# A change to a kernel

A Trainium2 kernel in raw Bass. Each change is traced through the code before it is run; then its result is given, and at the end why.

## The inputs

From the reference program:

~~~python
D_MODEL = 1024
BATCH = 1
SEQ = 256
DEPTH = 2
DEC_BATCH = 1
DEC_SEQ = 256
PAST_LEN = 128
N_EVEN = (DEPTH + 1) // 2
N_ODD = DEPTH // 2
EPS = 1e-6
SSD_HEADS = 16
SSD_HEAD_DIM = 64
SSD_INNER = SSD_HEADS * SSD_HEAD_DIM
SSD_GROUPS = 2
SSD_HPG = SSD_HEADS // SSD_GROUPS
SSD_STATE = 128
SSD_CONV = 3
SSD_CHUNK = 128
SSD_CONV_DIM = SSD_INNER + 2 * SSD_GROUPS * SSD_STATE
MLA_HEADS = 8
MLA_Q_LORA = 256
MLA_KV_LORA = 128
MLA_NOPE = 128
MLA_ROPE = 64
MLA_V = 128
MLA_QBLOCK = 128
ROPE_THETA = 10000.0
EVEN_IN = SSD_INNER + SSD_CONV_DIM + 2 * SSD_HEADS + MLA_Q_LORA + MLA_KV_LORA + MLA_ROPE
EVEN_MIX = SSD_INNER + MLA_HEADS * MLA_V
GLA_HEADS = 4
GLA_KEY = D_MODEL // 2
GLA_VAL = D_MODEL
GLA_HK = GLA_KEY // GLA_HEADS
GLA_HV = GLA_VAL // GLA_HEADS
GLA_GATE_RANK = 16
GLA_GATE_NORM = 16.0
GLA_CHUNK = 64
ODD_IN = 2 * GLA_KEY + 2 * GLA_VAL + 2 * GLA_GATE_RANK
D_FF = 2816
FFN_CONV = 3
kernel_name = 'hybrid_ssd_mla_gla_encoder'
~~~

The reference program's inputs, by name, type and shape:

~~~text
x_prompt: float32 [1, 256, 1024]
x_sample: float32 [1, 256, 1024]
hyb_w_in: float32 [1, 1024, 3040]
ssd_conv_w: float32 [1, 3, 1536]
ssd_conv_b: float32 [1, 1536]
ssd_a_log: float32 [1, 2, 16]
ssd_dt_bias: float32 [1, 2, 16]
ssd_d: float32 [1, 16]
ssd_norm_w: float32 [1, 1024]
mla_q_norm_w: float32 [1, 256]
mla_w_qb: float32 [1, 256, 1536]
mla_kv_norm_w: float32 [1, 128]
mla_w_kvb: float32 [1, 128, 2048]
hyb_w_out: float32 [1, 2048, 1024]
gla_w_in: float32 [1, 1024, 3104]
gla_w_gk2: float32 [1, 2, 16, 512]
gla_b_gk: float32 [1, 2, 512]
gla_norm_w: float32 [1, 256]
gla_w_out: float32 [1, 1024, 1024]
ffn_w_in: float32 [2, 1024, 5632]
ffn_conv_w: float32 [2, 3, 5632]
ffn_conv_b: float32 [2, 5632]
ffn_w_out: float32 [2, 2816, 1024]
norm_w: float32 [2, 4, 1024]
~~~

## The kernel

This version passes the check below. Parts that the changes do not touch are left out, as marked.

~~~python
from contextlib import ExitStack
import concourse.bass as bass
import numpy as np
from concourse import mybir
F32, F32R = mybir.dt.float32, mybir.dt.float32r
ACT, ALU, AX = mybir.ActivationFunctionType, mybir.AluOpType, mybir.AxisListType
P = 128
D = 1024
KD = D // P
SEQ, NREQ = 256, 2
T = SEQ * NREQ
NBLK = T // P
EPS = 1e-6
HEADS, HDIM = 16, 64
GHEADS = 8
QLORA, NOPE, ROPE, MHEADS = 256, 128, 64, 8
QSCALE = float(NOPE + ROPE) ** -0.5
GLA_HEADS, CH = 4, 64
# ... lines 19 to 25 left out
BASE, BLOCKS, _at = {}, [], 0
for _n, _c, _k in STREAM:
    BASE[_n] = _at
    _at += _c
    BLOCKS += [(_n, _u // len(_k), sum(_k[:_u % len(_k)]), _k[_u % len(_k)]) for _u in range(_c)]
TOTAL = _at
# ... lines 32 to 35 left out
    slot, after, loads, split_at = [], [], [], {}
# ... lines 37 to 51 left out
SLOT, AFTER, LOADS, SPLIT_AT = _slots()
# ... lines 53 to 60 left out
_at = 0
for _n, _c in [("norm", 64), ("cw", 36), ("cb", 12), ("dtb", 1), ("alog", 1), ("dskip", 8), ("ssdn", 8), ("qn", 2),
               ("kvn", 1), ("bgk", 8), ("glan", 2), ("fw0", 132), ("fw1", 132), ("fb0", 44), ("fb1", 44), ("eps", 1)]:
# ... lines 64 to 71 stand in the diff
        sems = {}
        def sem(name):
            if name not in sems:
                sems[name] = ctx.enter_context(nc.semaphore(name))
            return sems[name]
        def sb(name, cols, dtype=F32, stack=ctx, parts=P):
            return stack.enter_context(nc.sbuf_tensor(name, [parts, cols], dtype))
# ... lines 79 to 99 left out
        ident = sb("ident", P)
        ones = sb("ones", SEQ)
# ... lines 102 to 115 left out
        with ExitStack() as s:
            zbuf = sb("zbuf", KD * T, F32, s)
            mq = sb("mq", 4 * T, F32, s)
            co_hi = sb("co_hi", MHEADS * T, F32R, s)
            co_lo = sb("co_lo", MHEADS * T, F32R, s)
            cosin = sb("cosin", 2 * T, F32, s)
            cst = sb("cst", NCONST - P, F32, s)
# ... lines 123 to 132 stand in the diff
            with ExitStack() as q:
                qn_hi = sb("qn_hi", 2 * T, F32R, q)
                qn_lo = sb("qn_lo", 2 * T, F32R, q)
# ... lines 136 to 141 left out
                vp0 = sb("vp0", NBLK * 2 * P, F32, q)
                prob0 = sb("prob0", 4 * SEQ, F32, q)
                probT = sb("probT", 4 * SEQ, F32, q)
                stat = sb("stat", 32, F32, q)
# ... lines 146 to 156 stand in the diff
            g_lo = sb("g_lo", FF * T, F32R, s)
            sb("to_kk0", 592, F32, s)
            for i in range(SLOTS, MORE_SLOTS):
# ... lines 160 to 162 left out
        with ExitStack() as s:
# ... lines 164 to 168 left out
            with ExitStack() as q:
                vtok = sb("vtok", NBLK * D, F32, q)
# ... lines 171 to 195 left out
        bank = [ctx.enter_context(nc.psum_tensor(f"bank{i}", [P, T], F32)) for i in range(8)]
        def ck(t, c, n=1):
            return t[:, bass.ds(c * T, n * T)]
# ... lines 199 to 202 left out
        def prm(name, c=0):
            return par[:, bass.ds(PCOLS[name] + c, 1)]
        def con(name, n=P):
            return cst[:, CCOLS[name] - P:CCOLS[name] - P + n]
        def req(ap):
            return ap.rearrange("p (r s) -> p r s", r=NREQ)
# ... lines 209 to 289 left out
        def pe_out(pe, k, a_of_block, first_by_chunk=None, first_beside=None, banks_free=None):
# ... lines 291 to 307 left out
            for r in range(NREQ):
                done = 0
# ... lines 310 to 362 left out
        def act_out(act, k, m_tile, between=None):
# ... lines 364 to 388 left out
            def deviation(r):
                act.wait_ge(sem("out_ss"), of("out_ss", k) + r + 1)
                nc.scalar.activation(small[:, 8 + 2 * r:10 + 2 * r], bank[7][:, 2 * r:2 * r + 2], ACT.Sqrt,
                                     bias=prm("eps"), scale=1.0 / D).then_inc(sem("out_sd"), 1)
# ... lines 393 to 454 left out
        def dve_res(dve, k, m_tile):
# ... lines 456 to 466 left out
            def add(r, i):
# ... lines 468 to 549 left out
        def act_fin(act, l):
            base = BASE[f"fin{l}"]
            for t in range(FF):
                for u in range(2):
# ... lines 554 to 556 left out
                    nc.scalar.activation(cbuf[u][:], ubuf[u][:], ACT.Identity, bias=prm(f"fb{l}", u * FF + t),
                                         scale=prm(f"fw{l}", 2 * FF + u * FF + t)).then_inc(sem("fin_mid"), 1)
# ... lines 559 to 568 left out
        def dve_fin(dve, l):
            base = BASE[f"fin{l}"]
            def low(t):
                dve.wait_ge(sem("fin_hi"), of("fin_hi", l) + t + 1)
                nc.vector.tensor_tensor(ck(g_lo, t), cbuf[3][:], ck(g_hi, t).bitcast(F32), ALU.subtract).then_inc(
                    sem("fin_lo"), 1)
            for t in range(FF):
# ... lines 576 to 590 left out
                nc.vector.tensor_tensor(cbuf[3][:], cbuf[2][:], cbuf[1][:], ALU.mult).then_inc(
                    sem("fin_prod"), 1)
            low(FF - 1)
        def pool_fin(pool, l):
            base = BASE[f"fin{l}"]
# ... lines 596 to 602 left out
            return bank[(4, 5)[j] if j < 2 else 6 + j % 2 if j >= 21 else (0, 1, 3)[(j - 2) % 3]]
        def pe_hin(pe):
            base = BASE["hin"]
# ... lines 606 to 612 stand in the diff
                    pe.wait_ge(sem("hin_u"), j - 2)
                product(pe, base + j, hbank(j)[:], xw_hi, xw_lo,
                        beside={1: lambda: pe_res_sums(pe, -1), 6: lambda: pe_res_spread(pe, -1)} if j == 3 else None)
# ... lines 616 to 622 left out
            for j in range(2 * SIDE, 24):
                block(j)
                if 0 <= j - TURN0 < NBLK:
                    pe_x_turn(pe, j - TURN0)
                if j == 21:
                    pe.wait_ge(sem("hin_u"), 21)
# ... lines 629 to 632 left out
        def act_hin(act):
            base = BASE["hin"]
            def conv(t, ft):
                for u in range(2):
                    c = 2 * t + u - 4
                    act.wait_ge(sem("hin_u"), 2 * t + u + 1)
                    if c >= 2:
                        act.wait_ge(sem("hin_silu"), c - 1)
                    nc.scalar.activation(cbuf[u][:], ubuf[u][:], ACT.Identity, bias=prm("cb", c),
                                         scale=prm("cw", 12 + c)).then_inc(sem("hin_mid"), 1)
                for u in range(2):
# ... lines 644 to 646 left out
                    nc.scalar.activation(ck(xbc, c), cbuf[u][:], ACT.Silu).then_inc(sem("hin_silu"), 1)
            def gate(j):
# ... lines 649 to 651 left out
                act.wait_ge(sem("hin_u"), j + 1)
# ... lines 653 to 655 left out
            act_res_rstd(act, -1, base + 2)
            act_dt(act)
# ... lines 658 to 666 stand in the diff
                gate(j)
                i = j - TURN0
                if 0 <= i < NBLK:
                    act.wait_ge(sem("xs_T"), 2 * i + 1)
                    nc.scalar.activation(xtok[0][:, i * T:(i + 1) * T], bank[4][:],
                                         ACT.Copy).then_inc(sem("xtok_act"), 1)
# ... lines 673 to 675 left out
        def dve_hin(dve):
            base = BASE["hin"]
            for j in range(4):
                dve.wait_ge(mm, base + j + 1)
                scaled(dve, ck(mq, j), hbank(j)).then_inc(sem("hin_u"), 1)
# ... lines 681 to 683 left out
            def conv(t, ft):
                for u in range(2):
# ... lines 686 to 689 left out
                    scaled(dve, ubuf[u][:], hbank(2 * t + u)).then_inc(sem("hin_u"), 1)
# ... lines 691 to 693 left out
            turns(dve, CONV0, SIDE, conv)
            dve_dt_by_token(dve)
# ... lines 696 to 701 stand in the diff
                if j < 2 * Z0 + 2:
                    dve.wait_ge(sem("hin_taps"), 22 + 2 * u)
                else:
                    dve.wait_ge(sem("hin_zsilu"), j - 17)
                scaled(dve, ubuf[u][:], hbank(j)).then_inc(sem("hin_u"), 1)
                if j < 2 * Z0 + 2:
# ... lines 708 to 734 stand in the diff
            nc.scalar.activation(cbuf[2][0:64, :], mq[0:64, 0:T], ACT.Abs,
                                 bias=prm("dtb")[0:64]).then_inc(sem("dt_act"), 1)
            act.wait_ge(sem("dt_act"), 1)
            nc.scalar.activation(cbuf[2][0:64, :], cbuf[2][0:64, :], ACT.Exp, scale=-1.0).then_inc(sem("dt_act"), 1)
            nc.scalar.activation(small[0:64, 0:1], prm("alog")[0:64], ACT.Exp).then_inc(sem("dt_act"), 1)
            act.wait_ge(sem("dt_act"), 3)
            nc.scalar.activation(cbuf[3][0:64, :], cbuf[2][0:64, :], ACT.Ln,
                                 bias=ones[0:64, 0:1]).then_inc(sem("dt_act"), 1)
# ... lines 743 to 748 stand in the diff
                sem("dt_dve"), 1)
        def dve_dt(dve):
            def step(ins):
                ins.then_inc(sem("dt_dve"), 1)
            def done(k):
                dve.wait_ge(sem("dt_dve"), k)
            dve.wait_ge(sem("dt_act"), 4)
            done(1)
            step(nc.vector.tensor_tensor(dt_f, dt_f, cbuf[3][0:64, :], ALU.add))
            done(2)
            step(nc.vector.tensor_scalar(dta_f, dt_f, small[0:64, 0:1], -1.0, ALU.mult, ALU.mult))
# ... lines 760 to 783 stand in the diff
        def pe_x_turn(pe, i):
            if i == 0:
                pe.wait_ge(sem("hin_silu"), 12)
# ... lines 787 to 792 stand in the diff
                                               ck(xbc, half * 4 + c)[:, i * P:(i + 1) * P], ident[:])
# ... lines 794 to 800 stand in the diff
                last = nc.tensor.matmul(bank[6][:, s * SEQ:(s + 1) * SEQ],
                                        ck(xbc, 8 + g)[:, r * SEQ + s * P:r * SEQ + (s + 1) * P],
# ... lines 803 to 836 stand in the diff
            def add_square(c):
                pool.wait_ge(sem("ssd_sq"), c + 1)
                if c % 4:
                    if c % 4 > 1:
                        pool.wait_ge(sem("ssd_acc"), group_adds(c) - 1)
                    acc = group_rstd[c // 4]
                    nc.gpsimd.tensor_tensor(acc[:], acc[:], sqbuf[c % 2][:], ALU.add).then_inc(sem("ssd_acc"), 1)
# ... lines 844 to 909 stand in the diff
                act.wait_ge(sem("ssd_acc"), group_adds(c - 2))
            nc.scalar.activation(group_rstd[c // 4][:] if c % 4 == 0 else sqbuf[c % 2][:], ck(zbuf, c),
                                 ACT.Square).then_inc(sem("ssd_sq"), 1)
        def act_ssd(act):
            def square(c):
                act_ssd_square(act, c)
            for n in range(3, HEADS):
# ... lines 917 to 921 left out
        def act_group_deviation(act):
            for g in range(2):
                act.wait_ge(sem("ssd_ss"), g + 1)
# ... lines 925 to 928 left out
        def dve_ssd_norm(dve, c):
            dve.wait_ge(sem("ssd_rs"), NBLK * (c // 4 + 1))
            nc.vector.tensor_tensor(ck(zbuf, c), ck(zbuf, c), group_rstd[c // 4][:], ALU.mult).then_inc(
                sem("ssd_n"), 1)
        def act_ssd_high(act, c):
            act.wait_ge(sem("ssd_n"), c + 1)
            nc.scalar.activation(ck(xw_hi, c), ck(zbuf, c), ACT.Copy, scale=prm("ssdn", c)).then_inc(
                sem("ssd_hi"), 1)
        def dve_ssd_low(dve, c):
            dve.wait_ge(sem("ssd_hi"), c + 1)
            nc.vector.scalar_tensor_tensor(out=ck(xw_lo, c), in0=ck(zbuf, c), scalar=prm("ssdn", c),
                                           in1=ck(xw_hi, c).bitcast(F32), op0=ALU.mult,
                                           op1=ALU.subtract).then_inc(sem("ssd_lo"), 1)
# ... lines 942 to 999 stand in the diff
        def dve_mla_rstd(dve, i):
            dve.wait_ge(sem("mla_sd"), i + 1)
            nc.vector.reciprocal(cbuf[2 + i][:], cbuf[2 + i][:]).then_inc(sem("mla_rs"), 1)
        def dve_mla_scale(dve):
            for i in range(3):
                dve.wait_ge(sem("mla_rs"), min(i, 1) + 1)
                nc.vector.tensor_tensor(ck(mq, 1 + i), ck(mq, 1 + i), cbuf[2 + min(i, 1)][:],
                                        ALU.mult).then_inc(sem("mla_n"), 1)
        def act_mla_prep(act):
            act.wait_ge(sem("mla_n"), 3)
            act.wait_ge(sem("ssd_y"), 8)
            for i in range(2):
                nc.scalar.activation(ck(qn_hi, i), ck(mq, 2 + i), ACT.Copy, scale=prm("qn", i)).then_inc(
                    sem("mla_hi"), 1)
            act.wait_ge(sem("ssd_y"), 12)
            nc.scalar.activation(ckv_hi[:], ck(mq, 1), ACT.Copy, scale=prm("kvn")).then_inc(sem("mla_hi"), 1)
        def dve_mla_low(dve):
            for i, (dst, src, w) in enumerate(((ck(qn_lo, 0), ck(qn_hi, 0), prm("qn", 0)),
                                               (ck(qn_lo, 1), ck(qn_hi, 1), prm("qn", 1)),
                                               (ckv_lo[:], ckv_hi[:], prm("kvn")))):
                dve.wait_ge(sem("mla_hi"), i + 1)
# ... lines 1021 to 1027 stand in the diff
            dve.wait_ge(sem("rope_in"), 16)
            dve.wait_ge(sem("mla_kr"), 1)
            for i in range(2):
                nc.vector.tensor_tensor(kr_part[i][:], bank[2 + i][:], cosin[:, i * T:(i + 1) * T],
                                        ALU.mult).then_inc(sem("mla_kd"), 1)
        def dve_mla_prep(dve):
            dve.wait_ge(sem("mla_kd"), 2)
            dve.wait_ge(sem("ssd_y"), 16)
            for u in range(2):
                on = slice(64 * u, 64 * u + 64)
                nc.vector.tensor_tensor(kre[u][on, :], kr_part[0][on, :], kr_part[1][on, :],
                                        ALU.add).then_inc(sem("mla_kd"), 1)
        MLA_FIRST = ("rope", "q0", "k0", "rot", "v0", "v1", "q1", "k1")
        MLA_PARTS = ("q0", "k0", "v0", "v1", "rope", "q1", "k1", "rot")
        def mla_part(i, part):
            return 8 * i + (MLA_PARTS if i else MLA_FIRST).index(part) + 1
        def pe_mla(pe):
# ... lines 1045 to 1076 left out
            def rope(i):
                if i:
                    pe.wait_ge(sem("mla_act"), made(i, 3))
                else:
                    pe.wait_ge(w_lo, base + 1)
                    pe.wait_ge(sem("mla_lo"), 3)
                    pe.wait_ge(sem("ssd_y"), 13)
# ... lines 1084 to 1091 left out
                nc.tensor.matmul(bank[4 if i else 3][:], con("rot"), ubuf[0][:], start=True,
                                 stop=True).then_inc(sem("mla_g"), 1)
# ... lines 1094 to 1156 left out
                    pe.wait_ge(sem("ssd_acc"), 6)
                    nc.tensor.matmul(bank[7][:], ones[:, 0:P], group_rstd[1][:], start=True, stop=True).then_inc(
                        sem("ssd_ss"), 1)
# ... lines 1160 to 1172 left out
        def act_mla(act):
# ... lines 1174 to 1186 left out
            def soft(n):
# ... lines 1188 to 1191 left out
                for i in range(4):
                    nc.scalar.activation(prob[u][:, i * SEQ:(i + 1) * SEQ],
                                         bank[2 + i // 2][:, (i % 2) * SEQ:(i % 2 + 1) * SEQ], ACT.Exp,
                                         bias=stat[:, 16 * u + 4 + i:16 * u + 5 + i], scale=QSCALE,
# ... lines 1196 to 1307 left out
            pool.wait_ge(sem("ssd_y"), 2 * KD)
            pool.wait_ge(sem("ssd_acc"), group_adds(KD - 1))
# ... lines 1310 to 1391 left out
        def dve_carries(dve):
            chunks = gl[:].rearrange("p (d i c x) -> p d i c x", d=2, i=GLA_HEADS * NREQ, c=NCH)
            pairs = carry[:].rearrange("p (d i j) -> p d i j", d=2, j=8)
            for d in range(2):
                own, other = (6, 7) if d == 0 else (7, 6)
# ... lines 1397 to 1407 left out
            def add(d, to, a, c, x, n=1):
                ins = nc.vector.tensor_tensor(pairs[:, d, :, to:to + n], pairs[:, d, :, a:a + n],
# ... lines 1410 to 1417 left out
        def dve_gin(dve):
            base = BASE["gin"]
            def pick(t):
                nc.vector.tensor_copy(wsel[:], wgk[:, bass.ds(t * P, P)]).then_inc(sem("gate_w"), 1)
            def part(d):
                def body(t, ft):
# ... lines 1424 to 1439 left out
                    nc.vector.tensor_tensor_scan(out=way(d, gl[:, bass.ds(t * T, T)]),
                                                 data0=way(d, gmask[:, d:d + T]), data1=way(d, ubuf[0][:]),
# ... lines 1442 to 1499 left out
        def dve_zero_keys(dve, n):
            d = n % 2
            for c in ((0, 2) if d == 0 else (1, 3)):
                s0 = CH * (c + 1) if d == 0 else CH * (c - 1)
                nc.vector.memset(kks(n)[:, :, c * SEQ + s0:c * SEQ + s0 + CH], 0.0).then_inc(sem("kk_zero"), 1)
        def dve_keys(dve, n):
# ... lines 1506 to 1513 left out
            step = SEQ + CH
            if d == 0:
                own = kks(n)[:, :, 0:3 * step].rearrange("p r (c y) -> p r c y", y=step)[:, :, :, 0:CH]
                first, other = 0, 3
            else:
                own = kks(n)[:, :, CH:].rearrange("p r (c y) -> p r c y", y=step)[:, :, :, SEQ:]
# ... lines 1520 to 1525 left out
            for c in range(NCH):
                if cross(d, c):
                    s0, m, j = cross(d, c)
                    to = kks(n)[:, :, c * SEQ + s0 * CH:c * SEQ + (s0 + m) * CH].rearrange(
# ... lines 1530 to 1698 left out
        def dve_gla(dve):
            dve.wait_ge(mm, BASE["gin"] + 25)
            def gated(hd):
                dve.wait_ge(sem("gla_spread"), hd + 1)
                for w in range(2):
                    c = 2 * hd + w
                    if hd:
                        dve.wait_ge(sem("gla_fin"), 2 * c - 2)
                    nc.vector.scalar_tensor_tensor(out=ubuf[w][:], in0=ck(gqkv, 8 + c), scalar=prm("glan", w),
                                                   in1=rstd_bank(hd)[:], op0=ALU.mult, op1=ALU.mult).then_inc(
                                                       sem("gla_fin"), 1)
                    dve.wait_ge(sem("gla_fin"), 2 * c + 1)
                    nc.vector.tensor_tensor(ck(gg, c), ck(gg, c), ubuf[w][:], ALU.mult).then_inc(sem("gla_fin"), 1)
# ... lines 1712 to 1772 left out
        def pool_gla(pool):
            def squares(hd):
                pool.wait_ge(sem("gla_osq"), 2 * hd + 2)
                s0, s1 = gsq[2 * (hd % 2)], gsq[2 * (hd % 2) + 1]
                nc.gpsimd.tensor_tensor(s0[:], s0[:], s1[:], ALU.add).then_inc(sem("gla_sq"), 1)
# ... lines 1778 to 1785 left out
            for c in range(2):
                pool.wait_ge(sem("gla_hi"), c + 1)
                nc.gpsimd.tensor_tensor(ck(xw_lo, c), ck(gg, c), ck(xw_hi, c).bitcast(F32),
                                        ALU.subtract).then_inc(sem("gla_lo"), 1)
            lo(pool, nc.gpsimd, BASE["gout"] + 3)
            squares(3)
            for f in (4, 5):
                lo(pool, nc.gpsimd, BASE["gout"] + f)
        block = ctx.enter_context(nc.Block())
        @block.sync
        def _(sp):
            load(sp, 0)
            for r in range(NREQ):
                for i in range(PAIRS):
                    at = (r * KD + 2 * i) * SEQ
                    sp.dma_start(ckr(xres, 2 * i, r, 2), x_in[:, at:at + 2 * SEQ].rearrange(
                        "p (c s) -> p c s", s=SEQ)).then_inc(sem(f"x_in{r * PAIRS + i}"), 16)
            load(sp, 1)
# ... lines 1804 to 1809 stand in the diff
                    sp.wait_ge(sem("res_x"), of("res_x", 3) + r * PAIRS + i + 1)
                    sp.dma_start(ckr(out, 2 * i, r, 2), ckr(xres, 2 * i, r, 2)).then_inc(sem("out_stored"), 16)
            sp.wait_ge(sem("out_stored"), NREQ * PAIRS * 16)
        @block.scalar
        def _(act):
            act.dma_start(par[:], params).then_inc(sem("par_in"), 16)
            act_start(act)
            act.dma_start(cst[:], consts[:, P:NCONST]).then_inc(sem("cst_in"), 16)
# ... lines 1818 to 1847 left out
        def _(dve):
            nc.vector.memset(ones[:], 1.0).then_inc(sem("ones_set"), 1)
# ... lines 1850 to 1888 left out
def _layout(i):
# ... lines 1890 to 1897 left out
    cols = np.concatenate([misc, kv0 + a(P), q0 + a(QLORA), 1024 + a(1536), a(1024)])
# ... lines 1899 to 1905 left out
        queries.append(np.concatenate([_tiles(qb, c)[0] for c in (*nope, rope)], 1))
# ... lines 1907 to 1924 left out
    def put(name, v, rows=slice(None)):
# ... lines 1926 to 1929 left out
    for d in range(2):
        rows = slice(32 * d, 32 * d + 16)
# ... lines 1932 to 1942 left out
    put("eps", np.full((P, 1), EPS, f32))
    sample["par"] = par
    return sample
def _constants():
    f32 = np.float32
# ... lines 1948 to 1954 stand in the diff
    rot[src, n] = np.where(half < ROPE // 2, -1, 1)
    dup = np.zeros((P, P), f32)
# ... lines 1957 to 1963 stand in the diff
    gmask = np.tile((np.arange(T + CH) % CH != 0).astype(f32), (P, 1))
    return cst, np.concatenate(table, 1), np.concatenate([gmask, f32(QG) * up, f32(QG) * up.T], 1)
def kernel(**inputs):
# ... lines 1967 to 1969 left out
    data = _layout({k: np.asarray(v) for k, v in inputs.items()})
    cst, rope, glac = _constants()
    data |= {"cst": cst, "rope": rope, "glac": glac}
    arrays, aps = {}, {}
    for name, a in data.items():
        arrays[f"in_{name}"] = np.ascontiguousarray(a)
        aps[name] = nc.dram_tensor(f"in_{name}", a.shape, F32, kind="ExternalInput").ap()
# ... lines 1977 to 1982 left out
~~~

## The check

Each version is built for the chip and then run in the instruction-level simulator with its race detector on. The run must end, and the outputs must be finite and agree with the reference within bounds. A version can fail by a data race, a semaphore race, a deadlock, NaN or inf, wrong values, a read of memory that it has not written, or a refusal by the build. The simulator fills memory that was never written with NaN and refuses most reads of bytes that still belong to an earlier tile.

## Change 1, to the kernel above

~~~diff
--- before.py
+++ after.py
@@ -64,8 +64,9 @@
     PCOLS[_n] = _at
     _at += _c
 NPARAM = _at
-CCOLS = {"ident": 0, "maskF": 128, "maskB": 512, "rot": 896, "seldup": 1024, "selrot": 1152}
-NCONST = 1280
+CCOLS = {"ident": 0, "never": 128, "rot": 384, "seldup": 512, "selrot": 640}
+NCONST = 768
+NEVER = -2.0 ** 30
 def build_program(nc, x_in, w_stream, w_gk, params, consts, rope, glac, out):
     ctx = ExitStack()
     with ctx:
@@ -123,10 +124,10 @@
             with ExitStack() as q:
                 with ExitStack() as q2:
                     sb("xs_chunks", 8 * T, F32, q2)
-                    ebuf3 = sb("ebuf3", 3 * T, F32, q2)
+                    wx1 = sb("wx1", 4 * T, F32, q2)
                 xbc = sb("xbc", 12 * T, F32, q)
                 xtok = [sb("xtok0", NBLK * T, F32, q), xtok_late]
-                ebuf2 = sb("ebuf2", 3 * T, F32, q)
+                wx = [sb("wx0", 4 * T, F32, q), wx1]
                 sqbuf = [sb(f"sqbuf{i}", T, F32, q) for i in range(2)]
             with ExitStack() as q:
                 m_hyb = sb("m_hyb", KD * T, F32, q)
@@ -146,11 +147,15 @@
             vp, prob = [vp0, vp1], [prob0, prob1]
         with ExitStack() as s:
             sb("zbuf_mq", 12 * T, F32, s)
-            ebuf = [sb(f"ebuf{i}", 3 * T, F32, s) for i in range(2)] + [ebuf2, ebuf3]
-            cbm = sb("cbm", 4 * 3 * SEQ, F32, s)
+            ebuf = [sb(f"ebuf{i}", T, F32, s) for i in range(4)]
+            cbm = sb("cbm", 4 * T, F32, s)
             at_both = sb("at_both", T, F32R, s)
             at_lo = sb("at_lo", T, F32R, s, 64)
+            reach = [sb(f"reach{i}", T, F32, s) for i in range(2)]
+            gt = sb("gt", T, F32, s, 64)
             ident_r = sb("ident_r", 64, F32R, s)
+            eye_r = sb("eye_r", P, F32R, s)
+            never_r = sb("never_r", 2 * P, F32R, s)
             cols = sb("cols", NBLK * 2 * 64, F32, s)
         with ExitStack() as s:
             g_hi = sb("g_hi", FF * T, F32R, s)
@@ -606,7 +611,7 @@
             pe_start(pe, [hbank(j) for j in range(3)])
             def block(j):
                 if j == 22:
-                    pe.wait_ge(sem("cb_set"), 16)
+                    pe.wait_ge(sem("cb_set"), NBLK)
                 elif j == 23:
                     pe.wait_ge(sem("hin_u"), 22)
                 elif 5 <= j <= 20:
@@ -658,9 +663,10 @@
             his(act, base + 3)
             act_dt_log(act)
             act_mla_squares(act)
+            act_dt_far(act)
             turns(act, CONV0, SIDE, conv)
             act_mla_deviation(act)
-            act.wait_ge(sem("dt_dve"), 9)
+            act.wait_ge(sem("dt_dve"), 11)
             act.dma_start(at_both[64:128, :].bitcast(F32), at_lo[:].bitcast(F32)).then_inc(sem("at_in"), 16)
             turns(act, SIDE, Z0, conv)
             for j in range(2 * Z0, 24):
@@ -696,6 +702,7 @@
             turns(dve, SIDE, Z0, conv)
             dve.wait_ge(sem("cst_in"), 16)
             dve.wait_ge(sem("ident_in"), 16)
+            dve_picks(dve)
             for j in range(2 * Z0, 24):
                 u = j % 2
                 dve.wait_ge(mm, base + j + 1)
@@ -708,27 +715,26 @@
                     dve_mla_rstd(dve, u)
                 if 0 <= j - TURN0 < NBLK:
                     dve_x_turn(dve, j - TURN0)
-                if j == 20:
-                    dve.wait_ge(sem("cb_set"), 16)
                 if j == 21:
-                    dve_least(dve, 0)
-                    dve_least(dve, 1)
-                    dve_mask(dve, 0)
+                    dve_shift(dve, 0)
+                    dve_shift(dve, 1)
+                    dve_both_ways(dve, 0)
                 if j == 22:
-                    dve_mask(dve, 1)
-                    dve_least(dve, 2)
-                    dve_mask(dve, 2)
+                    dve_both_ways(dve, 1)
+                    dve_shift(dve, 2)
         def pool_hin(pool):
+            nc.gpsimd.memset(gt[:], 0.0).then_inc(sem("gt_zero"), 1)
+            nc.gpsimd.memset(w_f, 0.0).then_inc(sem("gt_zero"), 1)
             for at in range(BASE["hin"], BASE["hin"] + 22):
                 los(pool, at)
-            pool.wait_ge(sem("cb_set"), 16)
+            pool.wait_ge(sem("cb_set"), NBLK)
             pool_mask(pool, 0)
             pool_mask(pool, 1)
             los(pool, BASE["hin"] + 22)
             pool_mask(pool, 2)
         group_rstd = [rstd, sqacc]
-        dt_f, dta_f, a_f = (ebuf[0][0:64, i * T:(i + 1) * T] for i in range(3))
-        u_f = dta_f
+        dt_f, dta_f, sum_f, a_f = (wx[0][0:64, i * T:(i + 1) * T] for i in range(4))
+        u_f, w_f = (sqbuf[i][0:64, :] for i in range(2))
         DT_LEAST = 1e-30
         def act_dt(act):
             act.wait_ge(sem("hin_u"), 1)
@@ -743,6 +749,30 @@
         def act_dt_log(act):
             act.wait_ge(sem("dt_dve"), 2)
             nc.scalar.activation(cbuf[2][0:64, :], dt_f, ACT.Ln).then_inc(sem("dt_act"), 1)
+        def far(t, d, past):
+            rows, at = slice(32 * d, 32 * d + 32), P if past != d else 0
+            return t[rows, :].rearrange("p (r s) -> p r s", r=NREQ)[:, :, at:at + P]
+        gt_rows = nc.dram_tensor("gt_rows", (64, T), F32).ap()
+        REACH_AT = next(f for f in range(TOTAL) if AFTER[f] >= BASE["mla"])
+        def sp_reach(sp, c):
+            if c == 0:
+                sp.wait_ge(sem("dt_act"), 9)
+                sp.dma_start(gt_rows, gt[:]).then_inc(sem("gt_out"), 16)
+                sp.wait_ge(sem("gt_out"), 16)
+            if c >= 2:
+                sp.wait_ge(sem("ssd_far"), c - 1)
+            for u in range(2):
+                for d in range(2):
+                    row, at = 32 * d + 2 * c + u, P * (1 - d)
+                    to = req(reach[c % 2][u * HDIM:(u + 1) * HDIM, :])[:, :, at:at + P]
+                    sp.dma_start(to, req(gt_rows[row:row + 1, :])[:, :, at:at + P].broadcast_to([HDIM, NREQ, P])).then_inc(
+                        sem("reach_in"), 16)
+        def act_dt_far(act):
+            act.wait_ge(sem("gt_zero"), 2)
+            act.wait_ge(sem("dt_dve"), 12)
+            for d in range(2):
+                nc.scalar.activation(far(w_f, d, 0), far(u_f, d, 0), ACT.Exp).then_inc(sem("dt_act"), 1)
+                nc.scalar.activation(far(gt, d, 1), far(a_f, d, 1), ACT.Exp).then_inc(sem("dt_act"), 1)
         def dve_dt_first(dve):
             dve.wait_ge(sem("hin_u"), 1)
             nc.vector.tensor_scalar(dt_f, mq[0:64, 0:T], prm("dtb")[0:64], DT_LEAST, ALU.add, ALU.max).then_inc(
@@ -760,24 +790,36 @@
             done(3)
             for r in range(NREQ):
                 f = slice(r * SEQ, (r + 1) * SEQ)
-                step(nc.vector.tensor_tensor_scan(out=a_f[0:32, f], data0=ones[0:32, 0:SEQ], data1=dta_f[0:32, f],
+                step(nc.vector.tensor_tensor_scan(out=sum_f[0:32, f], data0=ones[0:32, 0:SEQ], data1=dta_f[0:32, f],
                                                   initial=0.0, op0=ALU.mult, op1=ALU.add))
-                step(nc.vector.tensor_tensor_scan(out=a_f[32:64, f][:, ::-1], data0=ones[32:64, 0:SEQ],
+                step(nc.vector.tensor_tensor_scan(out=sum_f[32:64, f][:, ::-1], data0=ones[32:64, 0:SEQ],
                                                   data1=dta_f[32:64, f][:, ::-1],
                                                   initial=0.0, op0=ALU.mult, op1=ALU.add))
             done(7)
+            for d in range(2):
+                rows, at = slice(32 * d, 32 * d + 32), P - 1 + d
+                total = req(sum_f[rows, :])
+                step(nc.vector.tensor_tensor(req(a_f[rows, :]), total,
+                                             total[:, :, at:at + 1].broadcast_to([32, NREQ, SEQ]), ALU.subtract))
+            done(9)
             step(nc.vector.tensor_copy(at_both[0:64, :], a_f))
-            done(8)
+            done(10)
             step(nc.vector.tensor_tensor(at_lo[:], a_f, at_both[0:64, :].bitcast(F32), ALU.subtract))
             dve.wait_ge(sem("dt_act"), 5)
             step(nc.vector.tensor_tensor(u_f, cbuf[2][0:64, :], a_f, ALU.subtract))
         def dve_dt_by_token(dve):
             dve.wait_ge(sem("dt_T"), 1)
             nc.vector.tensor_copy(cols[:], bank[2][:]).then_inc(sem("dt_dve"), 1)
+        def dve_picks(dve):
+            for h in (slice(0, 64), slice(64, 128)):
+                nc.vector.tensor_copy(ident_r[h, :], ident[h, h]).then_inc(sem("picks"), 1)
+            nc.vector.tensor_copy(eye_r[:], ident[:]).then_inc(sem("picks"), 1)
+            nc.vector.tensor_copy(never_r[:], con("never", 2 * P)).then_inc(sem("picks"), 1)
         def pe_dt_turn(pe):
-            pe.wait_ge(sem("dt_dve"), 10)
+            pe.wait_ge(sem("dt_dve"), 12)
+            pe.wait_ge(sem("dt_act"), 9)
             for b in range(NBLK):
-                for w, src in enumerate((a_f, u_f)):
+                for w, src in enumerate((w_f, u_f)):
                     last = nc.tensor.transpose(bank[2][:, b * P + w * 64:b * P + w * 64 + 64],
                                                src[:, b * P:(b + 1) * P], ident[0:64, 0:64])
             last.then_inc(sem("dt_T"), 1)
@@ -787,6 +829,7 @@
             else:
                 pe.wait_ge(sem("xtok_act"), i)
                 pe.wait_ge(sem("xtok_dve"), i)
+                pe.wait_ge(sem("wx_dve"), i)
             for half in range(2):
                 for c in range(4):
                     last = nc.tensor.transpose(bank[4 + half][:, c * P:(c + 1) * P],
@@ -794,7 +837,7 @@
                 last.then_inc(sem("xs_T"), 1)
             g, r = i // 2, i % 2
             if i:
-                pe.wait_ge(sem("cb_set"), 4 * i)
+                pe.wait_ge(sem("cb_set"), i)
             if i < 2:
                 pe.wait_ge(sem("mla_sd"), 2)
             for s in range(2):
@@ -803,34 +846,33 @@
                                         ck(xbc, 10 + g)[:, r * SEQ:(r + 1) * SEQ], start=True, stop=True)
             last.then_inc(sem("cb_mm"), 1)
         def dve_x_turn(dve, i):
-            g, r = i // 2, i % 2
             dve.wait_ge(sem("xs_T"), 2 * i + 2)
             nc.vector.tensor_copy(xtok[1][:, i * T:(i + 1) * T], bank[5][:]).then_inc(sem("xtok_dve"), 1)
             dve.wait_ge(sem("cb_mm"), i + 1)
-            for d, a, b, s0, to in ((0, 0, 256, 0, 128), (0, 256, 384, 384, 640), (1, 0, 128, 0, 0),
-                                    (1, 128, 384, 256, 384)):
-                at = (2 * g + r) * HEAD_COLS + to
-                nc.vector.tensor_tensor(cbm[:, at:at + b - a], bank[6][:, s0:s0 + b - a],
-                                        con("maskB" if d else "maskF", 384)[:, a:b],
-                                        ALU.mult).then_inc(sem("cb_set"), 1)
+            nc.vector.tensor_copy(cbm[:, i * T:(i + 1) * T], bank[6][:]).then_inc(sem("cb_set"), 1)
+            dve.wait_ge(sem("xtok_act"), i + 1)
+            dve.wait_ge(sem("dt_dve"), 13)
+            nc.vector.tensor_tensor(by_head(wx[0], i), by_head(bank[4], 0), far_weight(i, 0), ALU.mult).then_inc(
+                sem("wx_dve"), 1)
             if i == 0:
                 dve_mla_scale(dve)
-            if i == 2:
-                for h in (slice(0, 64), slice(64, 128)):
-                    nc.vector.tensor_copy(ident_r[h, :], ident[h, h]).then_inc(sem("ident_r_set"), 1)
-        HEAD_COLS = 768
-        TILES = ((0, 0, 0, 2 * P, P), (0, 1, P, P, 5 * P), (1, 1, 0, 2 * P, 3 * P), (1, 0, 0, P, 0))
-        def own_parts(t, r):
-            return t.rearrange("p (r s x) -> p r s x", r=NREQ, s=3)[:, r, 0::2]
+        def by_head(t, i):
+            return t[:, i * T:(i + 1) * T].rearrange("p (n x) -> p n x", x=HDIM)
+        def far_weight(i, half):
+            at = i * P + 32 * (i % 2) + GHEADS * half
+            return cols[:, at:at + GHEADS].unsqueeze(2).broadcast_to([P, GHEADS, HDIM])
         def pool_mask(pool, n):
-            e = ebuf[n % 4][:].rearrange("p (r x) -> p r x", r=NREQ)[:, :, 256:512]
-            m = cbm[:, (n // 8) * 3 * T:(n // 8 + 1) * 3 * T]
-            pool.wait_ge(sem("ssd_exp"), 8 * n + 7)
-            nc.gpsimd.tensor_tensor(e, e, m.rearrange("p (r x) -> p r x", r=NREQ)[:, :, 256:512],
-                                    ALU.mult).then_inc(sem("ssd_mb"), 1)
-            e = own_parts(ebuf[n % 4][:], 1)
-            pool.wait_ge(sem("ssd_exp"), 8 * n + 8)
-            nc.gpsimd.tensor_tensor(e, e, own_parts(m, 1), ALU.mult).then_inc(sem("ssd_mb"), 1)
+            e = ebuf[n % 4][:].rearrange("p (r x) -> p r x", r=NREQ)
+            own = cbm[:, (n // 8) * 2 * T:(n // 8 + 1) * 2 * T].rearrange("p (r q x) -> p r q x", r=NREQ, q=4)
+            pool.wait_ge(sem("ssd_both"), n + 1)
+            nc.gpsimd.tensor_tensor(e.rearrange("p r (s x) -> p r s x", s=2), e.rearrange("p r (s x) -> p r s x", s=2),
+                                    own[:, :, 0::3], ALU.mult).then_inc(sem("ssd_m"), 1)
+        def pool_far(pool, i):
+            pool.wait_ge(sem("cb_set"), NBLK)
+            pool.wait_ge(sem("xtok_dve"), i + 1)
+            pool.wait_ge(sem("dt_dve"), 13)
+            nc.gpsimd.tensor_tensor(by_head(wx[1], i), by_head(xtok[1], i), far_weight(i, 1), ALU.mult).then_inc(
+                sem("wx_pool"), 1)
         def group_adds(c):
             return c - c // 4
         def pool_ssd(pool):
@@ -844,66 +886,84 @@
             los(pool, BASE["mla"] - 1)
             for n in range(3, HEADS):
                 pool_mask(pool, n)
+                if n < 3 + NBLK:
+                    pool_far(pool, n - 3)
                 if n % 2 == 0 and n >= 6:
                     add_square((n - 6) // 2)
             for c in range(KD - 3, KD):
                 add_square(c)
         def abank(n, d):
             return bank[2 * (1 - n % 2) + d]
-        def dve_least(dve, n):
+        def dve_shift(dve, n):
             dve.wait_ge(sem("a_mm"), 2 * n + 2)
-            if n >= 4:
-                dve.wait_ge(sem("y_mm"), n - 3)
-            a_s = cols[:].rearrange("p (r s w n) -> p r s w n", r=NREQ, s=2, w=2)[:, :, :, 0]
-            e = ebuf[n % 4][:].rearrange("p (r x) -> p r x", r=NREQ)
-            for d in range(2):
-                a_l = abank(n, d)[:].rearrange("p (r s x) -> p r s x", r=NREQ, s=2)
-                for s in (1, 0) if d == 0 else (0, 1):
-                    mixed = s == d
-                    nc.vector.tensor_tensor(a_l[:, :, s] if mixed else e[:, :, 5 * P * s:5 * P * s + P], a_l[:, :, s],
-                                            a_s[:, :, s, 32 * d + n].unsqueeze(2).broadcast_to([P, NREQ, P]),
-                                            ALU.min).then_inc(sem("ssd_min"), 1)
-        def dve_mask(dve, n):
-            dve.wait_ge(sem("ssd_exp"), 8 * n + 4)
-            e = own_parts(ebuf[n % 4][:], 0)
-            nc.vector.tensor_tensor(e, e, own_parts(cbm[:, (n // 8) * 3 * T:(n // 8 + 1) * 3 * T], 0),
-                                    ALU.mult).then_inc(sem("ssd_m"), 1)
+            if n == 0:
+                dve.wait_ge(sem("dt_dve"), 13)
+            later = abank(n, 1)[:, SEQ:2 * SEQ].rearrange("p (s x) -> p s x", s=2)
+            u_s = cols[:].rearrange("p (b w n) -> p b w n", b=NBLK, w=2)[:, 2:4, 1, 32 + n]
+            nc.vector.tensor_tensor(later, later, u_s.unsqueeze(2).broadcast_to([P, 2, P]), ALU.add).then_inc(
+                sem("ssd_shift"), 1)
+        def dve_both_ways(dve, n):
+            dve.wait_ge(sem("ssd_exp"), EXPS * (n + 1))
+            nc.vector.tensor_tensor(ebuf[n % 4][:], ebuf[n % 4][:], abank(n, 1)[:], ALU.add).then_inc(
+                sem("ssd_both"), 1)
         def dve_ssd(dve):
+            def far_part(c):
+                dve.wait_ge(sem("far_mm"), c + 1)
+                dve.wait_ge(sem("reach_in"), 64 * (c + 1))
+                nc.vector.tensor_tensor(bank[6][:], bank[6][:], reach[c % 2][:], ALU.mult).then_inc(sem("ssd_far"), 1)
+            def skip(c):
+                dve.wait_ge(sem("ssd_far"), c + 1)
+                nc.vector.scalar_tensor_tensor(out=ck(xbc, c), in0=ck(xbc, c), scalar=prm("dskip", c),
+                                               in1=bank[6][:], op0=ALU.mult, op1=ALU.add).then_inc(
+                                                   sem("ssd_skip"), 1)
+            def near_part(c):
+                dve.wait_ge(sem("y_mm"), 2 * c + 2)
+                dve.wait_ge(sem("ssd_skip"), c + 1)
+                nc.vector.tensor_tensor(ck(xbc, c), ck(xbc, c), bank[4 + c % 2][:], ALU.add).then_inc(sem("ssd_y"), 1)
             def gated(c):
-                dve.wait_ge(sem("y_mm"), 2 * c + 2)
-                nc.vector.scalar_tensor_tensor(out=ck(xbc, c), in0=ck(xbc, c), scalar=prm("dskip", c),
-                                               in1=bank[4 + c % 2][:], op0=ALU.mult, op1=ALU.add).then_inc(
-                                                   sem("ssd_y"), 1)
                 dve.wait_ge(sem("ssd_y"), 2 * c + 1)
                 nc.vector.tensor_tensor(ck(zbuf, c), ck(zbuf, c), ck(xbc, c), ALU.mult).then_inc(sem("ssd_y"), 1)
             for n in range(HEADS):
+                c = n // 2
+                if n % 2:
+                    far_part(c)
+                elif n:
+                    near_part(c - 1)
+                if n + 2 < HEADS:
+                    dve_both_ways(dve, n + 2)
                 if n + 3 < HEADS:
-                    dve_least(dve, n + 3)
-                if 1 <= n < HEADS - 2:
-                    dve_mask(dve, n + 2)
-                if n % 2 == 0 and n:
-                    gated((n - 2) // 2)
+                    dve_shift(dve, n + 3)
+                if n % 2:
+                    skip(c)
+                elif n:
+                    gated(c - 1)
             dve_mla_low(dve)
             dve_mla_rotated(dve)
+            near_part(KD - 1)
             gated(KD - 1)
         def dve_group_rstd(dve, g, b):
             dve.wait_ge(sem("ssd_sd"), g + 1)
             nc.vector.reciprocal(group_rstd[g][:, b * P:(b + 1) * P],
                                  group_rstd[g][:, b * P:(b + 1) * P]).then_inc(sem("ssd_rs"), 1)
+        EXPS = 7
         def act_exps(act, n):
-            act.wait_ge(sem("a_mm"), 2 * n + 2)
+            def u_s(b, d):
+                return cols[:, bass.ds(b * P + 64 + 32 * d + n, 1)]
+            act.wait_ge(sem("a_mm"), 2 * n + 1)
             if n == 0:
-                act.wait_ge(sem("dt_dve"), 11)
+                act.wait_ge(sem("dt_dve"), 13)
             if n >= 4:
                 act.wait_ge(sem("y_mm"), n - 3)
-            for r in range(NREQ):
-                for d, s, l0, w, at in TILES:
-                    if r == 0:
-                        act.wait_ge(sem("ssd_min"), 4 * n + 2 * d + 2)
-                    e = ebuf[n % 4][:, r * HEAD_COLS + at:r * HEAD_COLS + at + w]
-                    nc.scalar.activation(e, e if w == P else abank(n, d)[:, r * SEQ + l0:r * SEQ + l0 + w],
-                                         ACT.Exp, bias=cols[:, bass.ds((2 * r + s) * P + 64 + 32 * d + n, 1)]).then_inc(
-                                             sem("ssd_exp"), 1)
+            for b in range(NBLK):
+                at = slice(b * P, (b + 1) * P)
+                nc.scalar.activation(ebuf[n % 4][:, at], abank(n, 0)[:, at], ACT.Exp, bias=u_s(b, 0)).then_inc(
+                    sem("ssd_exp"), 1)
+            act.wait_ge(sem("ssd_shift"), n + 1)
+            for b in range(2):
+                o = abank(n, 1)[:, b * P:(b + 1) * P]
+                nc.scalar.activation(o, o, ACT.Exp, bias=u_s(b, 1)).then_inc(sem("ssd_exp"), 1)
+            o = abank(n, 1)[:, SEQ:2 * SEQ]
+            nc.scalar.activation(o, o, ACT.Exp).then_inc(sem("ssd_exp"), 1)
         def act_ssd_square(act, c):
             act.wait_ge(sem("ssd_y"), 2 * c + 2)
             if c >= 3:
@@ -942,58 +1002,71 @@
         def pe_spread(pe, n, first=False):
             v = n % 2
             if first:
-                pe.wait_ge(sem("ident_r_set"), 2)
+                pe.wait_ge(sem("picks"), 4)
                 pe.wait_ge(sem("dt_dve"), 11)
                 pe.wait_ge(sem("at_in"), 16)
             else:
-                pe.wait_ge(sem("ssd_exp"), 8 * n - 8)
+                pe.wait_ge(sem("ssd_both"), n - 1)
             for d in range(2):
                 pick = ident_r[:, 32 * d + n:32 * d + n + 1].to_broadcast([P, P])
-                nc.tensor.matmul(abank(v, d)[:], pick, at_both[:], start=True, stop=True).then_inc(sem("a_mm"), 1)
+                nc.tensor.matmul(abank(v, d)[:].rearrange("p (b x) -> p b x", b=NBLK), never_r[:, d * P:(d + 1) * P],
+                                 eye_r[:].unsqueeze(1).broadcast_to([P, NBLK, P]), start=True, stop=False)
+                nc.tensor.matmul(abank(v, d)[:], pick, at_both[:], start=False, stop=True).then_inc(sem("a_mm"), 1)
         def pe_ssd(pe):
+            def far_part(c):
+                if c == 0:
+                    pe.wait_ge(sem("wx_dve"), NBLK)
+                    pe.wait_ge(sem("hin_u"), 23)
+                else:
+                    pe.wait_ge(sem("ssd_skip"), c)
+                if c == 4:
+                    pe.wait_ge(sem("wx_pool"), NBLK)
+                for r in range(NREQ):
+                    for s in range(2):
+                        b, cb_at = 2 * r + s, (2 * (c // 4) + r) * T + (1 + s) * P
+                        w_at, o_at = b * T + (c % 4) * P, r * SEQ + (1 - s) * P
+                        last = nc.tensor.matmul(bank[6][:, o_at:o_at + P], wx[c // 4][:, w_at:w_at + P],
+                                                cbm[:, cb_at:cb_at + P], start=True, stop=True)
+                last.then_inc(sem("far_mm"), 1)
             def y(n):
                 c, u = n // 2, n % 2
                 if n == 0:
                     pe.wait_ge(sem("xtok_act"), NBLK)
                     pe.wait_ge(sem("xtok_dve"), NBLK)
                 pe.wait_ge(sem("ssd_m"), n + 1)
-                pe.wait_ge(sem("ssd_mb"), 2 * n + 2)
                 if c >= 2 and u == 0:
                     pe.wait_ge(sem("ssd_y"), 2 * c - 3)
-                for r in range(NREQ):
-                    for i, (s, l0, at, w) in enumerate(((0, 0, 128, 256), (1, 0, 384, 256), (0, 0, 0, 128),
-                                                        (1, P, 640, 128))):
-                        e_at, x_at = r * HEAD_COLS + at, (2 * r + s) * T + (c % 4) * P + u * HDIM
-                        last = nc.tensor.matmul(bank[4 + c % 2][u * HDIM:(u + 1) * HDIM,
-                                                                r * SEQ + l0:r * SEQ + l0 + w],
-                                                xtok[c // 4][:, x_at:x_at + HDIM], ebuf[n % 4][:, e_at:e_at + w],
-                                                start=i == 0, stop=i == 3)
+                for b in range(NBLK):
+                    at, x_at = slice(b * P, (b + 1) * P), b * T + (c % 4) * P + u * HDIM
+                    last = nc.tensor.matmul(bank[4 + c % 2][u * HDIM:(u + 1) * HDIM, at],
+                                            xtok[c // 4][:, x_at:x_at + HDIM], ebuf[n % 4][:, at], start=True,
+                                            stop=True)
                 last.then_inc(sem("y_mm"), 1)
             for n in range(HEADS):
                 if n + 3 < HEADS:
                     pe_spread(pe, n + 3)
+                if n % 2 == 0:
+                    far_part(n // 2)
                 if n == HEADS - 1:
                     pe_mla_prep(pe)
                 y(n)
-                if n == 14:
-                    pe.wait_ge(sem("hin_u"), 24)
-                    pe.wait_ge(sem("ssd_acc"), 3)
-                    nc.tensor.matmul(bank[6][:], ones[:, 0:P], group_rstd[0][:], start=True, stop=True).then_inc(
-                        sem("ssd_ss"), 1)
+            pe.wait_ge(sem("ssd_skip"), KD)
+            pe.wait_ge(sem("ssd_acc"), 3)
+            nc.tensor.matmul(bank[6][:], ones[:, 0:P], group_rstd[0][:], start=True, stop=True).then_inc(
+                sem("ssd_ss"), 1)
         def act_mla_squares(act):
             act.wait_ge(sem("hin_u"), 4)
             for i in range(3):
-                nc.scalar.activation(ebuf[1][:, i * T:(i + 1) * T], ck(mq, 1 + i), ACT.Square).then_inc(
-                    sem("mla_sq"), 1)
+                nc.scalar.activation(ebuf[i][:], ck(mq, 1 + i), ACT.Square).then_inc(sem("mla_sq"), 1)
         def act_mla_deviation(act):
-            act.wait_ge(sem("dt_dve"), 10)
+            act.wait_ge(sem("dt_dve"), 12)
             for i, n in enumerate((P, QLORA)):
                 act.wait_ge(sem("mla_ss"), i + 1)
                 nc.scalar.activation(cbuf[2 + i][:], bank[6 + i][:], ACT.Sqrt, bias=prm("eps"),
                                      scale=1.0 / n).then_inc(sem("mla_sd"), 1)
         def pe_mla_squares(pe):
             pe.wait_ge(sem("mla_sq"), 3)
-            sq = [ebuf[1][:, i * T:(i + 1) * T] for i in range(3)]
+            sq = [ebuf[i][:] for i in range(3)]
             nc.tensor.matmul(bank[6][:], ones[:, 0:P], sq[0], start=True, stop=True).then_inc(sem("mla_ss"), 1)
             nc.tensor.matmul(bank[7][:], ones[:, 0:P], sq[1], start=True, stop=False)
             nc.tensor.matmul(bank[7][:], ones[:, 0:P], sq[2], start=False, stop=True).then_inc(sem("mla_ss"), 1)
@@ -1021,7 +1094,7 @@
                 nc.vector.scalar_tensor_tensor(out=dst, in0=ck(mq, 1 + (i + 1) % 3), scalar=w, in1=src.bitcast(F32),
                                                op0=ALU.mult, op1=ALU.subtract).then_inc(sem("mla_lo"), 1)
         def pe_mla_prep(pe):
-            pe.wait_ge(sem("ssd_exp"), 8 * HEADS - 8)
+            pe.wait_ge(sem("ssd_both"), HEADS - 1)
             nc.tensor.matmul(bank[2][:], con("seldup"), ck(mq, 0), start=True, stop=True)
             nc.tensor.matmul(bank[3][:], con("selrot"), ck(mq, 0), start=True, stop=True).then_inc(sem("mla_kr"), 1)
         def dve_mla_rotated(dve):
@@ -1804,6 +1877,9 @@
             load(sp, 2)
             sp.dma_start(ident[:], consts[:, 0:P]).then_inc(sem("ident_in"), 16)
             for f in range(3, TOTAL):
+                if f == REACH_AT:
+                    for c in range(KD):
+                        sp_reach(sp, c)
                 load(sp, f)
             for r in range(NREQ):
                 for i in range(PAIRS):
@@ -1948,7 +2024,7 @@
     n = np.arange(P)
     eye = np.eye(P, dtype=f32)
     up = (n[None, :] >= n[:, None]).astype(f32)
-    one = np.ones((P, P), f32)
+    never = f32(NEVER) * np.concatenate([1 - up.T, 1 - up], 1)
     half = n % ROPE
     rot = np.zeros((P, P), f32)
     src = np.where(half < ROPE // 2, n + ROPE // 2, n - ROPE // 2)
@@ -1957,7 +2033,7 @@
     dup[64 + half, n] = 1
     selrot = np.zeros((P, P), f32)
     selrot[64 + src % ROPE, n] = np.where(half < ROPE // 2, -1, 1)
-    cst = np.concatenate([eye, up, one, up, up.T, one, up.T, rot, dup, selrot], 1)
+    cst = np.concatenate([eye, never, rot, dup, selrot], 1)
     inv = (f32(1.0) / (f32(10000.0) ** (np.arange(0, ROPE, 2, dtype=f32) / f32(ROPE)))).astype(f32)
     ang = np.arange(SEQ, dtype=f32)[:, None] * inv[None, :]
     table = [np.tile(np.tile(t(ang).T.astype(f32), (4, 1)), (1, NREQ)) for t in (np.cos, np.sin)]
~~~

### Trace

1. Inventory, in diff order.
- Constants: `CCOLS` drops the masks for `never`; `NCONST` goes 1280 to 768.
- Buffers: `wx1` over the tail of `xbc`; `wx0` replaces `ebuf2`; `ebuf` becomes four of T; `cbm` 4T; new `reach`, `gt`, `eye_r`, `never_r`.
- `pe_hin`, `act_hin`, `dve_hin`, `pool_hin`: `cb_set` thresholds, `act_dt_far`, `dve_picks`, `dve_shift`, `dve_both_ways`, two Pool memsets.
- dt chain: `sum_f`, `a_f`, `u_f`, `w_f`; `dt_dve` renumbered; `gt_rows` in DRAM and `sp_reach` with `reach_in`.
- x turn: `wx_dve`, and `far_weight` from `cols`.
- SSD: `pool_far`, far matmuls into bank 6, `ssd_far`, `ssd_skip`, `ssd_both`, `ssd_shift`; `EXPS = 7`.
- `pe_spread`: never matmul plus pick. `pe_ssd`: first `ssd_ss` moved after the loop. MLA squares use `ebuf[0..2]`.
- SP: `sp_reach` for c = 0..7 ahead of load `REACH_AT`. The host builds `never`.

2. Space. The second stack after `zbuf_mq` holds ebuf 4T, cbm 4T, at_both T, at_lo T, reach 2T, gt T = 13T = 6656 columns, plus 64 + 128 + 256 + 512 = 960, so 7616. It lies over `co_hi` and `co_lo`, 8192 columns, so `cosin` is not touched. `cst` shrinks by 512 columns and the xbc group grows by 512, leaving `sqbuf` where it was. Overlaps with tensors in unprinted lines cannot be settled.

3. dt counts. First 1, add 2, dta 3, four scans 7, two `a_f` 9, copy 10, `at_lo` 11, `u_f` 12, `cols` 13. `done(7)`, `done(9)` and `done(10)` match the producers. On ACT: four, Ln 5, then four exponentials 9. `act_dt_far` waits 12; `u_f` needs `dt_act` 5, issued earlier, so there is no cycle. `pe_dt_turn` waits 12 and 9, so both sources exist. The unwritten halves of `w_f` and `gt` are memset, and `gt_zero` 2 precedes the ACT writes.

4. Is the stale `pe.wait_ge(sem("dt_dve"), 11)` in `pe_spread(0)` a race? It used to name the copy out of bank 2, now number 13, and `abank(0, 0)` is bank 2. But `picks` >= 4 is also awaited, and `dve_picks` is issued on DVE after `dve_dt_by_token`. VectorE is a strict FIFO, and counting four picks already relies on DVE completing in order. The picks wait covers the copy.

5. Values. Forward `a` is the sum minus its value at 127, so it is >= 0 in the first half and <= 0 in the second. Thus `w = exp(ln dt - a)` <= dt and `gt = exp(a)` <= 1; backward mirrors this at 128. The never matmul gives out[s, l] = never[l, s], which for d=0 is -2^30 where l < s, and for d=1 where s < l. The exponentials become 0 there. No overflow arises from these.

6. Indices. `own[:, :, 0::3]` selects (s0,l0) and (s1,l1). The far part uses `(1 + s) * P`, selecting (s0,l1) and (s1,l0), with output at `(1 - s) * P`. For c=5, w_at = b*T + P in `wx[1]`, heads 10 and 11. `far_weight(i, half)` picks row 32*(i%2) + 8*half. Reach rows 32d+2c+u with column P*(1-d) hit the filled half of `gt`. All agree.

7. Reuse of `wx[0]`. Block 0 overwrites `dt_f` only after `dt_dve` 13, which follows `dt_T`, which follows `dt_act` 9; the readers of all four parts are done. Bank 4 is read by ACT, then DVE after `xtok_act` i+1; PE's next turn waits `wx_dve` i. `wx1` over xbc chunks 8..11 is written after `cb_set` 4, past the CB matmuls.

8. Main loop, trips 0, 13, 15. PE n=0 spreads 3 on `ssd_both` 2, met by `dve_both_ways(1)` at j=22. DVE n=0 does both(2), shift(3). DVE n=13: far 6, both(15) needs `ssd_exp` 112, so exps(15), with a_mm from PE n=12 and `ssd_shift` 16 from DVE n=12. PE n=14 far 7 waits `ssd_skip` 7 from DVE n=13. After n=15 PE waits `ssd_skip` 8, from `skip(7)`. No cycle. Bank 6: far 0 waits `hin_u` 23, block 22's read. The dropped `hin_u` 24 concerned bank 7's block 23, whose DVE read precedes all of `dve_ssd`.

9. Operands. Pool touches only SBUF. Each DVE tensor_tensor has at most one PSUM input; bank 6 is written as fp32. The separate far matmuls with `start=True` use disjoint columns and never accumulate, so cleared bits do no harm.

10. `reach_in`. SP for c=0 waits `dt_act` 9 and `gt_out` 16, then issues four DMAs of +16. For c=1 there is no wait, since `if c >= 2` fails, so four more follow at once. Eight DMAs, worth 128, can be in flight on one semaphore. DVE `far_part(0)` waits `reach_in` >= 64. Does 64 mean the c=0 quartet has landed?

11. The Trainium skill's DMA page says completion is not FIFO per issuing engine, and that two in-flight DMAs sharing a semaphore let the later one's early increments fill the count. The 64 can be built partly from c=1's increments while a slice of `reach[0]` is missing. The middle repeats it: c=2 starts on `ssd_far` 1 while c=1 may be outstanding, and DVE waits 128 with up to 192 possible. At c=7 the total 512 is unambiguous, but earlier waits are not. Could another wait close it? `far_mm` says nothing of DMA, and SP waits only on `gt_out` and `ssd_far`. Nothing closes it. The code's own input loads use one semaphore each, `x_in{...}`.

12. SP deadlock? Loads before `REACH_AT` have AFTER below `BASE["mla"]`; the withheld ones need an MLA product first. The SSD loop needs only `BASE["mla"] - 1`. `_slots` is unprinted, but nothing shown forms a cycle. The DRAM round trip is ordered by `gt_out`.

13. Weighing. Arithmetic, PSUM handoffs and counts hold in the printed lines. The one open fault is `dve.wait_ge(sem("reach_in"), 64 * (c + 1))`, an intermediate threshold that different DMAs' increments can meet. It is present from c=0 on. The stale read of `reach` is its consequence, so the expected report is a semaphore race. The remaining doubt is whether the detector orders DMAs of one queue.

Verdict before the run: it fails with a semaphore race (chance of passing: 24 in 100).

### Result

The version failed with a semaphore race.

~~~text
SemaphoreRace: DVE (I-3315) waits for semaphore $120 reach_in >= 64, which can be met by SP (I-116) (incremented it to 16), SP (I-117) (incremented it to 32), SP (I-118) (incremented it to 48), SP (I-119) (incremented it to 64) and also by SP (I-120) (incremented it to 80), SP (I-121) (incremented it to 96), SP (I-122) (incremented it to 112), SP (I-123) (incremented it to 128): on hardware the wait may pass after either.
~~~

## Trying a fix

Steps 10 and 11 found this fault. In the message, SP I-116 to I-119 are the c=0 quartet that DVE I-3315 needs for 64, and I-120 to I-123 are c=1's. Each `reach` slot needs its own semaphore; `ssd_far` already orders a slot's refill after its wait.

~~~diff
--- before.py
+++ after.py
@@ -767,5 +767,5 @@
                     to = req(reach[c % 2][u * HDIM:(u + 1) * HDIM, :])[:, :, at:at + P]
                     sp.dma_start(to, req(gt_rows[row:row + 1, :])[:, :, at:at + P].broadcast_to([HDIM, NREQ, P])).then_inc(
-                        sem("reach_in"), 16)
+                        sem(f"reach_in{c % 2}"), 16)
         def act_dt_far(act):
             act.wait_ge(sem("gt_zero"), 2)
@@ -910,5 +910,5 @@
             def far_part(c):
                 dve.wait_ge(sem("far_mm"), c + 1)
-                dve.wait_ge(sem("reach_in"), 64 * (c + 1))
+                dve.wait_ge(sem(f"reach_in{c % 2}"), 64 * (c // 2 + 1))
                 nc.vector.tensor_tensor(bank[6][:], bank[6][:], reach[c % 2][:], ALU.mult).then_inc(sem("ssd_far"), 1)
             def skip(c):
~~~

For c=0 and c=1 the two quartets now count apart, each to 64. Quartet c+2 follows SP's wait for `ssd_far` c+1, which follows DVE's wait for quartet c, so no later increment can fill a threshold. Four refills per slot end at 256 each. One extra semaphore is a small risk. The larger one is a hidden fault in buffer overlaps or the withheld loads, which rest on lines left out. Chance of passing: 77 in 100.

The patched version passed the check.

The run confirms that both hunks together clear the report and that no other fault stops this check; it was not run on a chip. The patch cures the fault at the price of one more semaphore, and two quartets may still be in flight. The forecast's "Four refills per slot" is off: each slot gets four quartets, so three refills, and 256 stands.

## Why change 1 failed

The rule is on the Trainium skill's DMA page: completion is not FIFO per issuing engine, and two in-flight DMAs that share a semaphore let the later one's early increments fill the count. Before the change these lines had no such stream to guard. By that page a chip could be harmed too: `far_part` could multiply bank 6 by rows of `reach` not yet landed (not run).

The trace in hindsight. The verdict was right, and steps 10 and 11 decided it. Step 11, in saying that SP waits only on `gt_out` and `ssd_far`, leaves out the wait on `dt_act` that step 10 names; that wait comes before every `reach_in` DMA and closes nothing. Step 4 is wrong that counting four picks relies on DVE completing in order: 4 is the full count of `picks`, so that wait needs no order among them. Its conclusion rests on the order of the DVE queue alone. The result settles the doubt of step 13: the checker does not let the order of DMAs on one queue decide such a wait. The patched version, which differs only in `reach_in`, also bears out the closings of steps 4 to 9 under this check, among them the old threshold 11 in `pe_spread` and the handoffs of bank 6. Steps 2 and 12 rested partly on left-out lines, the unprinted tensors and `_slots`, and both said so; the pass shows no overlap fault or deadlock there.

To carry over. When a change streams DMAs through alternating buffers on one semaphore, check that each increment which a wait does not count is ordered after that wait, or after the increments that the wait counts; otherwise the threshold does not identify which buffer has landed. A semaphore for each buffer meets this where a buffer's refill already follows the wait for its last fill.
